# A change to a kernel

A Trainium2 kernel in Tile for eight cores. Each change is traced through the code before it is run; then its result is given, and at the end why.

## The inputs

From the reference program:

~~~python
D_MODEL = 1024
BATCH = 1
SEQ = 512
DEPTH = 2
N_HEADS = 16
HEAD_DIM = D_MODEL // N_HEADS
N_KV_HEADS = 4
GROUP = N_HEADS // N_KV_HEADS
ROT_DIM = HEAD_DIM // 4
ROPE_THETA = 500000.0
WINDOW = 128
BLOCK = 128
CONV_WIDTH = D_MODEL
CONV_K = 3
D_FF = -(-8 * D_MODEL // (3 * 256)) * 256
Q_W = N_HEADS * HEAD_DIM
KV_W = N_KV_HEADS * HEAD_DIM
IN_COLS = Q_W + 2 * KV_W + 3 * CONV_WIDTH + 2 * D_MODEL
RMS_EPS = 1e-6
NEG_INF = -1e30
kernel_name = "hybrid_gated_swa_shortconv_encoder"
_drawn_inputs = setup_float32
def setup_float32(seed: int = 0) -> dict:
    key = jax.random.key(0)
    ks = jax.random.split(key, 16)
    f32 = jnp.float32
    def nrm(k, shape, fan_in):
        return jax.random.normal(k, shape, f32) * (fan_in ** -0.5)
    def gain(k):
        return 1.0 + 0.05 * jax.random.normal(k, (DEPTH, D_MODEL), f32)
    return {
        "x": jax.random.normal(ks[0], (BATCH, SEQ, D_MODEL), f32),
        "g_pre_mix": gain(ks[1]),
        "w_in": nrm(ks[2], (DEPTH, D_MODEL, IN_COLS), D_MODEL),
        "attn_sink": 0.5 * jax.random.normal(ks[3], (DEPTH, N_HEADS), f32),
        "conv_w": nrm(ks[4], (DEPTH, CONV_K, CONV_WIDTH), CONV_K),
        "w_attn_proj": nrm(ks[5], (DEPTH, Q_W, D_MODEL), Q_W),
        "w_conv_proj": nrm(ks[6], (DEPTH, CONV_WIDTH, D_MODEL), CONV_WIDTH),
        "w_out": nrm(ks[7], (DEPTH, D_MODEL, D_MODEL), D_MODEL),
        "g_post_mix": gain(ks[8]),
        "g_pre_ffn": gain(ks[9]),
        "w_gate": nrm(ks[10], (DEPTH, D_MODEL, D_FF), D_MODEL),
        "w_up": nrm(ks[11], (DEPTH, D_MODEL, D_FF), D_MODEL),
        "w_down": nrm(ks[12], (DEPTH, D_FF, D_MODEL), D_FF),
        "g_post_ffn": gain(ks[13]),
    }
def setup_float32(seed=0):
    import zlib
    import numpy as np
    out = dict(_drawn_inputs(seed))
    spreads = {}
    factors = {'attn_sink': 8.0}
    for name, (base, spread) in spreads.items():
        noise = np.random.default_rng([zlib.crc32(name.encode()), seed]).standard_normal(out[name].shape)
        drawn = base * np.exp(spread * noise) if base else spread * noise
        out[name] = __import__('jax').numpy.asarray(drawn.astype(out[name].dtype))
    for name, factor in factors.items():
        out[name] = (out[name] * factor).astype(out[name].dtype)
    return out
def setup_inputs():
    return {k: jnp.asarray(v).astype(jnp.bfloat16) for k, v in setup_float32(0).items()}
~~~

## The kernel

This version passes the check below. Parts that the changes do not touch are left out, as marked.

~~~python
import re
import numpy as np
import ml_dtypes
from concourse import bass, mybir
_CORES = ("core_a", "core_b", "hbm")
AF = mybir.ActivationFunctionType
OP = mybir.AluOpType
BF = mybir.dt.bfloat16
F32 = mybir.dt.float32
I32 = mybir.dt.int32
G8 = [list(range(8))]
D = 1024
SEQ = 512
CH = 2
CW = SEQ // CH
NB = CW // 128
EPS = 1e-6
FK = 22
NF = 352
def input_shard_spec():
    c = _CORES
    return {
        "g_post_mix": (None, c),
        "g_pre_ffn": (None, c),
        "g_post_ffn": (None, c),
        "attn_sink": (None, c),
        "conv_w": (None, None, c),
        "w_attn_proj": (None, None, c),
        "w_conv_proj": (None, None, c),
        "w_out": (None, None, c),
        "w_gate": (None, None, c),
        "w_up": (None, None, c),
        "w_down": (None, None, c),
    }
def _consts():
    ident = np.eye(128, dtype=np.float32)
    i = np.arange(128)
    mask_prev = np.where(i[None, :] >= i[:, None], 0.0, -1e30)
    mask_next = np.where(i[None, :] <= i[:, None], 0.0, -1e30)
    swap = np.zeros((128, 128), np.float32)
    for h in range(2):
        for j in range(8):
            a, b = h * 64 + j, h * 64 + j + 8
            swap[a, b] = swap[b, a] = 1.0
    id2 = np.concatenate([np.eye(64), np.eye(64)], axis=1)
    sw2 = np.concatenate([swap[:64, :64], swap[:64, :64]], axis=1)
    dup = np.concatenate([np.concatenate([id2, sw2], axis=1), np.zeros((64, 256))], axis=0)
    return np.concatenate([ident, mask_prev, mask_next, swap, dup], axis=1).astype(ml_dtypes.bfloat16)
def _rope():
    pos = np.arange(SEQ, dtype=np.float32)
    ang = np.stack([pos * np.float32(500000.0 ** (-(2.0 * j) / 16.0)) for j in range(8)])
    cos = np.concatenate([np.cos(ang), np.cos(ang)])
# ... lines 53 to 174 stand in the diff
    ENGINES = ("PE", "DVE", "ACT", "POOL", "SP")
    TICK = 3.4133
# ... lines 177 to 182 stand in the diff
        self.slots = slots
        self.filler = None
    def add(self, name, eng, dur, deps, emit, alloc=None, uses=(), dma=None, follows=()):
        assert name not in self.at, name
        self.at[name] = len(self.ops)
        m = re.match(r"(?:send[a-z]+)?([01i])([01])(.*)", name)
        lead = bool(m) and (m.group(2) == "0" or m.group(3) in self.SHARED)
        choice = dur if isinstance(dur, dict) else {eng: dur}
        self.ops.append(
            dict(
                name=name,
                choice=choice,
                two=isinstance(dur, dict),
                deps=list(deps),
                emit=emit,
                alloc=[] if alloc is None else (alloc if isinstance(alloc, list) else [alloc]),
                uses=list(uses),
                dma=dma,
                follows=list(follows),
                lead=lead,
            )
        )
    def prepare(self):
        ops = self.ops
        n = len(ops)
        self.pred = pred = [[self.at[d] for d in o["deps"]] for o in ops]
        self.maker = maker = {k: i for i, o in enumerate(ops) for _, k in o["alloc"]}
        self.users = {k: 0 for k in maker}
        for i, o in enumerate(ops):
            for k in o["uses"]:
                self.users[k] += 1
                if maker[k] not in pred[i]:
                    pred[i].append(maker[k])
        self.head = [[self.at[d] for d in o["follows"]] for o in ops]
        self.tail = [[] for _ in ops]
        self.succ = [[] for _ in ops]
        for i in range(n):
            for j in pred[i]:
                self.succ[j].append(i)
            for j in self.head[i]:
                self.tail[j].append(i)
        self.prio = prio = [0.0] * n
        left = [len(s) for s in self.succ]
        todo = [i for i in range(n) if not left[i]]
        while todo:
# ... lines 228 to 233 left out
            prio[i] = d + max([prio[j] for j in self.succ[i]], default=0.0)
# ... lines 235 to 238 left out
    def order(self, nudge=()):
        ops, pred, succ, head, tail, maker = self.ops, self.pred, self.succ, self.head, self.tail, self.maker
        n = len(ops)
        prio = [p + self.bias * o["lead"] for p, o in zip(self.prio, ops)]
        for i, d in nudge:
            prio[i] += d
# ... lines 245 to 247 left out
        held = {c: [[0.0, None] for _ in range(k)] for c, k in self.slots.items()}
# ... lines 249 to 251 left out
        fifo = 0.0
        reader = {}
        cols = {}
        streak = {}
        TICK, PHASE = self.TICK, self.PHASE
        def rate(k):
            if k not in streak:
                if cols.get(k - 1, 0.0) >= 3060:
                    streak[k] = rate_streak(k - 1) + 1
                else:
                    streak[k] = 0
            return (0.000833, 0.000417)[1] if streak[k] == 1 else (0.000833 if streak[k] == 0 else 0.000513)
        def rate_streak(k):
            rate(k)
            return streak[k]
        def matmul(t, c):
            while c > 0:
                k = int((t + PHASE) / TICK)
                r = rate(k)
                room = (k + 1) * TICK - PHASE - t
                m = min(c, room / r + 1e-6)
                cols[k] = cols.get(k, 0.0) + m
                t += m * r
                c -= m
            return t
        out = []
        for _ in range(n):
            best = None
            for i, r in ready.items():
                o = ops[i]
                if o["alloc"]:
                    ts = sorted(
                        s[0] for s in held[o["alloc"][0][0]] if s[1] is None or users[s[1]] == 0
                    )
                    if len(ts) < len(o["alloc"]):
                        continue
                    r = max(r, ts[len(o["alloc"]) - 1])
                for e, d in o["choice"].items():
                    f = free[e]
                    t = r if r > f else f
# ... lines 292 to 301 stand in the diff
                gap = t - free["PE"]
                if self.filler and gap > 0.5:
                    f = min(
                        (s for s in held["pz"] if (s[1] is None or users[s[1]] == 0) and s[0] <= free["PE"] + 0.1),
                        key=lambda s: s[0],
                        default=None,
                    )
                    if f is not None:
                        g = free["PE"] + 0.05
                        while True:
                            k = int((g + PHASE) / TICK)
                            if g + 256 * rate(k) > t - 0.15:
                                break
                            out.append((g, n, "PE"))
                            g = matmul(g, 256)
                        f[0] = max(f[0], g)
                free["PE"] = fin = matmul(t, o["choice"][e])
            else:
                free[e] = fin = t + o["choice"][e]
            begun[i] = fin
            x = fin + self.LAT[e]
            if o["dma"] is not None:
                s = max(fifo, t + {"POOL": 0.37, "SP": 1.2}[e])
                fifo = s + o["dma"]
                x = fifo + {"POOL": 0.33, "SP": 0.9}[e]
            end[i] = x
            for c, k in o["alloc"]:
                s = min((s for s in held[c] if s[1] is None or users[s[1]] == 0), key=lambda s: s[0])
                s[0], s[1] = x, k
            for k in o["uses"]:
                users[k] -= 1
                if e != "PE":
                    reader[k] = (e, x)
                for s in held[ops[maker[k]]["alloc"][0][0]]:
                    if s[1] == k:
                        s[0] = max(s[0], x)
            for j in succ[i] + tail[i]:
                missing[j] -= 1
                if not missing[j]:
                    ready[j] = max([end[p] for p in pred[j]] + [begun[p] for p in head[j]])
# ... lines 342 to 349 left out
def kernel(tc, ins, outs):
# ... lines 351 to 355 left out
    plan = Plan({"pz": 3, "ps": 4, "pm": 1})
    add = plan.add
    T = {}
    with (
# ... lines 360 to 363 left out
        tc.psum_pool(name="pm", bufs=1) as pm,
    ):
# ... lines 366 to 372 left out
        def mt(key):
            t = T[key] = pm.tile([128, CW], F32, name="sm")
# ... lines 375 to 392 left out
        gxf = keep.tile([128, 8], F32, name="gxf")
# ... lines 394 to 396 left out
        gt = keep.tile([128, 9], F32, name="gt")
# ... lines 398 to 400 left out
        sink = keep.tile([128, 4], F32, name="sink")
        nsink = keep.tile([128, 4], F32, name="nsink")
        xR = [keep.tile([128, NB, 128], F32R, name=f"xR{c}") for c in range(CH)]
        fill = keep.tile([128, 256], BF, name="fill")
        taps = keep.tile([128, 2, 3, 128], BF, name="taps")
        win = ins["w_in"]
        kvo = (pid // 2) * 64
        col = {
# ... lines 409 to 411 left out
            "cb": pid * 128 + 1536,
            "cc": pid * 128 + 2560,
            "cx": pid * 128 + 3584,
            "ga": pid * 128 + 4608,
            "gb": pid * 128 + 5632,
        }
        W = [dict(), dict()]
        for l in range(2):
            for n in ("q", "kv", "cc", "cx", "cb", "ga", "gb", "w_conv_proj", "w_attn_proj", "w_out"):
# ... lines 421 to 424 left out
        def pieces(l, n, parts):
# ... lines 426 to 431 left out
            if n in col:
                width = 64 if n in ("k", "v") else 128
                t = W[l]["kv"] if width == 64 else W[l][n]
# ... lines 435 to 456 left out
        def load(l, n, after, parts=1, depth=2):
            for i, (dur, dst, s) in enumerate(pieces(l, n, parts)):
# ... lines 459 to 470 left out
                add(name, "SP", 1.2 if name == "load0k0" else 0.38, prev + list(after), emit, dma=dur, follows=load.queue[-1:])
# ... lines 472 to 493 left out
        uniq = {id(b): b for b in bufs.values()}.values()
        with tc.collective(replica_groups=G8, shared_outs=[b[:] for b in uniq], sems=n_sems) as cc:
            sems = list(cc.sems)
            def send_now(dst, src, pattern):
                s = sems.pop(0)
                inc = cc.remote_dma_broadcast_einops(
                    dst, src, remote_sem=s, repeat=pattern, sizes={"a": 16} if "a b" in pattern else None
                )
                return cc.wait_inc(s, inc, acquire=[dst])
# ... lines 503 to 509 left out
            def pe(name, dur, deps, f, **k):
                add(name, "PE", dur, deps, f, **k)
# ... lines 512 to 531 left out
                        w[:].bitcast(I32),
                        T[k + "ms"][:].bitcast(I32),
                        -0.5,
                        float(0x5F3759DF),
                        op0=OP.mult,
                        op1=OP.add,
                    )
                def hh():
                    h = wk(k + "h", [128, NB], F32, "nh" + k[1:])
                    for b in range(NB):
                        w = T[k + "w"][:, b : b + 1]
                        r = V.scalar_tensor_tensor(
                            h[:, b : b + 1], w, T[k + "ms"][:, b : b + 1], w, op0=OP.mult, op1=OP.mult
                        )
                    return r
                def qq():
                    q = wk(k + "q", [128, NB], F32, "nq" + k[1:])
                    return V.scalar_tensor_tensor(
                        q[:], T[k + "h"][:], -10.0 / 3.0, T[k + "h"][:], op0=OP.add, op1=OP.mult
                    )
                def fin():
                    y = wk(k + "y", [128, NB], F32R, "ny" + k[1:])
                    return V.scalar_tensor_tensor(
                        y[:], T[k + "q"][:], 5.0, T[k + "w"][:], op0=OP.add, op1=OP.mult
                    )
                p = k + "r"
                for s, d, f in (("n1", 0.072, seed), ("n3", 0.26, hh), ("n4", 0.072, qq), ("y", 0.072, fin)):
                    dve(k + s, d, [p], f)
                    p = k + s
            def pre_scale(k, recv, square):
                rsqrt(k, recv)
                def bc():
                    p = mt(k + "pb")
                    for b in range(NB):
                        i = PE.matmul(
                            p[:, b * 128 : (b + 1) * 128],
                            T[k + "y"][:, b : b + 1].broadcast_to([128, 128]),
                            identf[:],
                            start=True,
# ... lines 571 to 577 stand in the diff
                    [],
                    lambda: A.activation(wk(k + "R", [128, CW], F32, "R" + k[1:])[:], T[k + "pb"][:], AF.Copy),
                    uses=[k + "pb"],
                )
                if square:
                    act(
                        k + "R2",
                        0.264,
                        [],
                        lambda: A.activation(wk(k + "R2", [128, CW], F32, "RR" + k[1:])[:], T[k + "pb"][:], AF.Square),
                        uses=[k + "pb"],
                    )
            def sums(k, src, scale, depss, n, l, c, uses=()):
                S = T[n, l, c]
                def part(b):
                    def f(e):
                        if e == "ACT":
                            j = wk(f"{k}ja{b}", [128, 128], BF, f"sja{b}")
                            return A.activation(
                                j[:], src()[:, b, :], AF.Square, scale=scale, accum_out=S[:, b, 0:1]
                            )
                        j = wk(f"{k}jd{b}", [128, 128], BF, f"sjd{b}")
                        return V.scalar_tensor_tensor(
                            j[:],
                            src()[:, b, :],
                            scale * scale,
                            src()[:, b, :],
                            op0=OP.mult,
                            op1=OP.mult,
                            accum_out=S[:, b, 0:1],
                        )
                    eng = {"ACT": 0.26} if uses else {"ACT": 0.293, "DVE": 0.263}
                    add(f"{k}s{b}", None, eng, depss[b] + ["sums0"], f, uses=uses)
                for b in range(NB):
                    part(b)
                send(
                    f"send{n}{l}{c}",
                    [k + "s0", k + "s1"],
                    lambda: bufs[n, l, c][:],
# ... lines 617 to 620 left out
            def xpose(k, src, ds, g, n, l, c, idn):
# ... lines 622 to 626 left out
                pe(k + "tr", 385, ds, tr, alloc=("ps", k + "xt"))
                act(
                    k + "xg",
                    0.358,
                    ["gt"],
# ... lines 632 to 635 left out
            def mm(k, bank, half, w, rhs, deps, m=128, parts=2, xd=([], [])):
                step = 8 // parts
                prev = []
                for i in range(parts):
# ... lines 640 to 653 left out
                    name = k if i == parts - 1 else f"{k}_{i}"
                    if i == 0 and half == 0:
                        pe(name, 256 * step, deps + xd[i], f, alloc=("pz", bank))
# ... lines 657 to 659 left out
            def rowmm(k, n_ks, w, rhs, depss):
# ... lines 661 to 663 left out
                for i, (n_k, deps) in enumerate(zip(n_ks, depss)):
# ... lines 665 to 680 left out
                    name = k if k0 == total else f"{k}_{i}"
                    if i == 0:
                        pe(name, 256 * n_k, deps, f, alloc=("pz", k))
# ... lines 684 to 688 left out
            def post(k, l, c, gi, n, nxt, xdep):
# ... lines 690 to 698 left out
                for b in range(NB):
                    def up(b=b):
                        return V.scalar_tensor_tensor(
                            xR[c][:, b, :],
                            T[k + "pg"][:, b, :],
                            T[k + "y"][:, b : b + 1].bitcast(F32),
                            xR[c][:, b, :].bitcast(F32),
# ... lines 706 to 711 left out
                xpose(k2, lambda b: xR[c][:, b, :], [k + "x0", k + "x1"], g, nn, nl, c, identf[:])
                sums(k2, lambda: xR[c][:].bitcast(F32), 8.0 / 3.0 / 32.0, [[k + "x0"], [k + "x1"]], nn + "s", nl, c)
            def final(k, l, c, n_ks, w, rhs, depss):
                S = T["fs", l, c]
                for b in range(NB):
# ... lines 717 to 720 left out
                    for i, (n_k, deps) in enumerate(zip(n_ks, depss)):
# ... lines 722 to 734 left out
                        if i == 0:
                            pe(name, 128 * n_k, deps, f, alloc=("pz", kb + "p"))
# ... lines 737 to 744 left out
                    act(kb + "s", 0.26, ["sums0", kb + "p"], sq, uses=[kb + "p"])
# ... lines 746 to 791 left out
                    dve(kb + "pg", 0.2, ["gpost1", kb + "p", kb + "s"], pg, uses=[kb + "p"])
                    def up(kb=kb, b=b):
                        o = wk(kb + "xo", [128, 128], BF, "xo" + kb[1:])
                        return V.scalar_tensor_tensor(
                            o[:], T[kb + "pg"][:], T[kb + "y"][:], xR[c][:, b, :].bitcast(F32), op0=OP.mult, op1=OP.add
# ... lines 797 to 812 left out
            def gain(n, l):
                i = 8 if n == "pre_mix" else l
                return gt[:, i : i + 1]
# ... lines 816 to 821 left out
            dve("fill0", 0.2, [], ones)
            def act0():
                d = A.dma_start(out=gx[:], in_=ins["g_pre_mix"][0].rearrange("(p k) -> p k", p=128))
                A.activation(wk("act0", [1, 128], BF, "act0")[:], onesb[:], AF.Tanh)
                return d
            act("act0", 2.4, ["fill0"], act0)
# ... lines 828 to 833 left out
            sp("id", 0.1, lambda: SP.dma_start(out=cst[:, 0:128], in_=cdram[:, 0:128]))
            xload(1)
            xload(2)
            dve("init", 0.14, ["id"], lambda: V.tensor_copy(identf[:], ident))
            def sums0():
# ... lines 839 to 843 left out
            dve("sums0", 0.7, [], sums0)
            dve("gxf", 0.08, ["act0"], lambda: V.tensor_copy(gxf[:], gx[:]))
            def g_pe():
                p = mt("pg")
                return PE.matmul(p[:, 0:9], gv[:], ident[0:9, 0:9], start=True, stop=True)
            pe("g_pe", 220, ["gvl0", "gvl1", "gvl2", "id"], g_pe, alloc=("pm", "pg"))
            dve("gt", 0.1, [], lambda: V.tensor_copy(gt[:], T["pg"][:, 0:9]), uses=["pg"])
            def mk_taps():
                for l in range(2):
                    for i in range(3):
                        r = V.tensor_scalar(taps[:, l, i, :], ident, gt[:, 2 + 3 * l + i : 3 + 3 * l + i], None, op0=OP.mult)
                return r
            dve("taps", 1.0, ["gt"], mk_taps)
            for h in range(2):
# ... lines 858 to 866 left out
                pe(f"gp_pe{h}", 470, [f"gpl{h}", "fill0"], gp_pe, alloc=("ps", f"pg{h + 1}"))
# ... lines 868 to 880 left out
            def sk_pe():
                p = mt("psk")
                return PE.matmul(p[:, 0:4], onesb[:], sk1[:], start=True, stop=True)
            pe("sk_pe", 220, ["skl", "fill0"], sk_pe, alloc=("pm", "psk"))
            def sk():
                V.tensor_copy(sink[:], T["psk"][:, 0:4])
                return V.tensor_scalar(nsink[:], T["psk"][:, 0:4], -1.0, None, op0=OP.mult)
            dve("sink", 0.2, [], sk, uses=["psk"])
            def tab0():
                V.memset(tab[:, 0, :], 1.0)
                return V.memset(tab[:, 1, :], 0.0)
            dve("tab0", 0.8, [], tab0)
            load(0, "k", [], 1, 99)
            load(0, "v", [], 1, 99)
            for h in range(2):
                sp(
# ... lines 897 to 901 left out
                    ["tab0"],
# ... lines 903 to 906 left out
            sp("skl", 0.01, lambda: SP.dma_start(
                out=sk1[:], in_=ins["attn_sink"][:, :].flatten().rearrange("(o f) -> o f", o=1)))
            sp("gvl0", 0.01, lambda: SP.dma_start(
                out=gv[2:8, :], in_=ins["conv_w"][:, :, :].rearrange("l k c -> (l k) c")))
            sp("gvl1", 0.01, lambda: SP.dma_start(out=gv[0:2, :], in_=ins["g_pre_ffn"][:, :]))
            sp("gvl2", 0.01, lambda: SP.dma_start(out=gv[8:9, :], in_=ins["g_pre_mix"][1:2, bass.ds(pid * 128, 128)]))
            for c in range(CH):
                for j in range(4):
                    k = f"i{c}t{j}"
                    for b in range(NB):
# ... lines 917 to 929 left out
                        if b == 0:
                            pe(f"{k}_{b}", 256, [x, "id"], tr, alloc=("ps", k))
                        else:
                            pe(f"{k}_{b}", 300, [x, f"{k}_0"], tr, uses=[k])
                    for i in range(2):
                        kk = 2 * j + i
                        def xev(e, kk=kk, i=i, k=k, c=c):
                            s = T[k][:, i * CW : (i + 1) * CW]
                            if e == "ACT":
                                return A.activation(xT[c][:, kk, :], s, AF.Copy, scale=gxf[:, kk : kk + 1])
                            return V.tensor_scalar(xT[c][:, kk, :], s, gxf[:, kk : kk + 1], None, op0=OP.mult)
                        add(f"i{c}e{kk}", None, {"ACT": 0.358, "DVE": 0.39}, ["gxf", f"{k}_1"], xev, uses=[k])
# ... lines 942 to 954 left out
            for n in ("cc", "cx", "cb", "ga", "gb"):
                load(0, n, [], 1, 99 if n in ("cc", "cx") else 4)
# ... lines 957 to 959 left out
            for c in range(CH):
                dve(
                    f"xR{c}",
                    0.2,
                    ["xin"],
                    lambda c=c: V.tensor_copy(xR[c][:], xin[:, c * NB : (c + 1) * NB, :]),
# ... lines 966 to 980 left out
            def layer(l):
                kr, vn, uu = f"{l}kr", f"{l}vn", f"{l}u"
                def shared():
                    wk(kr, [128, SEQ], BF, "kr")
                    wk(vn, [128, 4, 64], BF, "Vn")
                    u = wk(uu, [128, SEQ + 2], BF, "u")
                    V.memset(u[:, 0:1], 0.0)
                    return V.memset(u[:, SEQ + 1 : SEQ + 2], 0.0)
                dve(f"sh{l}", 0.14, ["01osb", "00cw", "01cw"] if l else [], shared)
                for c in range(CH):
                    first_half(l, c, kr, vn, uu)
                for c in range(CH):
                    second_half(l, c)
            def first_half(l, c, kr, vn, uu):
# ... lines 995 to 1000 left out
                for n, bank, half in (
                    ("kv", "b0", 0),
                    ("q", "b0", 1),
                    ("cc", "b1", 0),
                    ("cx", "b1", 1),
                    ("cb", "b2", 0),
                    ("ga", "b3", 0),
                    ("gb", "b3", 1),
                ):
                    w = W[l][n]
                    ld = loaded(l, "k") + loaded(l, "v") if n == "kv" else loaded(l, n)
# ... lines 1012 to 1021 left out
                def R():
                    return T[k + "xR"]
                def qkv():
                    return V.tensor_tensor(
                        wk(k + "qkv", [128, 2, CW], BF, "qkv" + k[1:])[:],
# ... lines 1027 to 1030 left out
                dve(k + "qkv", 0.6, [k + "xR", k + "kv", k + "q"], qkv, uses=[k + "b0"])
                for t, trig in (("rc", cos), ("rs", sin)):
                    dve(
                        k + t,
                        0.335,
                        [k + "qkv"] + (["tab0", "tab1", "tab2"] if l == 0 else []),
                        lambda t=t, trig=trig: V.tensor_tensor(
                            wk(k + t, [128, 2, CW], BF, t + k[1:])[:],
                            T[k + "qkv"][:],
# ... lines 1040 to 1043 left out
                def rot(n, half, m, a, b, dst):
                    def f():
                        p = st(k + n + "p")
                        PE.matmul(p[:, 0:CW], a, T[k + "rc"][0:m, half, :], start=True, stop=False)
                        return PE.matmul(p[:, 0:CW], b, T[k + "rs"][0:m, half, :], start=False, stop=True)
                    pe(k + n + "p", 720 if n == "k" else 512, [k + "rc", k + "rs"] + (["cst"] if l == 0 else []), f, alloc=("ps", k + n + "p"))
# ... lines 1050 to 1054 left out
                rot("k", 0, 64, id2, sw2, lambda: T[kr][:, cs])
                rot("q", 1, 128, ident, swap, lambda: wk(k + "qr", [128, CW], BF, "qr" + k[1:])[:])
                def vt():
                    p = st(k + "vt")
                    for b in range(NB):
                        r = PE.matmul(
                            p[:, b * 64 : (b + 1) * 64],
                            T[k + "qkv"][64:128, 0, b * 128 : (b + 1) * 128],
# ... lines 1063 to 1067 left out
                pe(k + "vt", 128, [k + "qkv"], vt, alloc=("ps", k + "vt"))
                def vnb(e):
                    dst = T[vn][:, c * NB : (c + 1) * NB, :].rearrange("p b d -> p (b d)")
                    if e == "ACT":
                        return A.activation(dst, T[k + "vt"][:, 0:128], AF.Copy)
                    return V.tensor_copy(dst, T[k + "vt"][:, 0:128])
                add(k + "vn", None, {"ACT": 0.16, "DVE": 0.2}, [f"sh{l}"], vnb, uses=[k + "vt"])
# ... lines 1075 to 1082 left out
                ev(
                    "ccr",
                    "cc",
                    [k + "xR2", k + "cx"],
                    lambda: T[k + "xR2"][:],
                    lambda: wk(k + "ccr", [128, CW], BF, "ccr" + k[1:])[:],
                )
                ev(
                    "uu",
                    "cx",
                    [k + "ccr", f"sh{l}"],
                    lambda: T[k + "ccr"][:],
                    lambda: T[uu][:, 1 + c * CW : 1 + (c + 1) * CW],
                )
                ev(
                    "cbr",
                    "cb",
                    [k + "xR"],
                    lambda: R()[:],
                    lambda: wk(k + "cbr", [128, CW], BF, "cbr" + k[1:])[:],
                )
                o = c * CW
                def cw():
                    p = st(k + "cw")
                    for i in range(3):
                        r = PE.matmul(
                            p[:, 0:CW], taps[:, l, i, :], T[uu][:, o + i : o + i + CW], start=(i == 0), stop=(i == 2)
                        )
                    return r
                pe(k + "cw", 768, ["taps", f"{l}0uu", f"{l}1uu"], cw, alloc=("ps", k + "cw"))
                dve(
                    k + "cv",
                    0.335,
                    [k + "cbr"],
                    lambda: V.tensor_tensor(T[k + "cbr"][:], T[k + "cw"][:, 0:CW], T[k + "cbr"][:], op=OP.mult),
                    uses=[k + "cw"],
                )
                send(f"sendv{l}{c}", [k + "cv"], lambda: bufs["v", l, c][:], lambda: T[k + "cbr"][:])
                def gg():
                    t = wk(k + "gg", [128, 2, CW], BF, "gg" + k[1:])
# ... lines 1123 to 1128 left out
                dve(k + "gg", 0.6, [k + "ga", k + "gb", k + "xR"], gg, uses=[k + "b3"])
                act(
                    k + "tg",
                    0.52,
                    [k + "gg"],
                    lambda: A.activation(T[k + "gg"][:], T[k + "gg"][:], AF.Tanh, scale=0.5),
                )
                for b in range(NB):
# ... lines 1137 to 1150 left out
                    def sc(bs=bs, k0=k0, k1=k1, nk=nk, g=g, kb_=kb_):
                        p = [st(f"{kb_}{h}S") for h in range(2)]
                        for h in range(2):
                            hs = slice(h * 64, (h + 1) * 64)
                            r = PE.matmul(
                                p[h][:, 0 : nk * 128],
                                T[k + "qr"][hs, bs],
                                T[kr][hs, k0 * 128 : k1 * 128],
# ... lines 1159 to 1174 left out
                    pe(
                        kb_ + "S",
                        128 * (nk + 2 * (nk - 1)) + 200,
                        [k + "qr"] + [x + "kr" for x in need],
                        sc,
                        alloc=[("ps", f"{kb_}{h}S") for h in range(2)],
# ... lines 1181 to 1204 left out
                    dve(
                        kb_ + "nm",
                        0.08,
                        [f"{kb_}0mx", f"{kb_}1mx", "sink"],
                        lambda kb_=kb_: V.scalar_tensor_tensor(
# ... lines 1210 to 1217 left out
                    dve(
# ... lines 1219 to 1221 left out
                        lambda kb_=kb_: V.tensor_tensor(
                            T[kb_ + "es"][:], T[kb_ + "nm"][:], sink[:, 2 * l : 2 * l + 2], op=OP.add
# ... lines 1224 to 1231 left out
                    dve(
# ... lines 1233 to 1235 left out
                        lambda kb_=kb_: V.tensor_tensor(
# ... lines 1237 to 1245 left out
                    for h in range(2):
# ... lines 1247 to 1260 left out
                        pe(i + "pt", 128 * nk, [i + "dg", i + "P"], ptr, alloc=("ps", i + "pt"))
# ... lines 1262 to 1267 left out
                        def pv(i=i, h=h, bs=bs, k0=k0, nk=nk, first=(b == 0 and h == 0)):
                            if first:
                                st(k + "oT")
                            for j in range(nk):
                                r = PE.matmul(
                                    T[k + "oT"][h * 64 : (h + 1) * 64, bs],
                                    T[vn][:, k0 + j, :],
# ... lines 1275 to 1279 left out
                        d = [i + "PT"] + [x + "vn" for x in need]
                        if b == 0 and h == 0:
                            pe(i + "pv", 128 * nk, d, pv, alloc=("ps", k + "oT"))
                        else:
                            pe(i + "pv", 128 * nk, d + [f"{k}a00pv"], pv, uses=[k + "oT"])
                act(
                    k + "osb",
                    0.264,
                    [f"{k}a{b}{h}pv" for b in range(NB) for h in range(2)],
                    lambda: A.activation(wk(k + "osb", [128, CW], BF, "osb" + k[1:])[:], T[k + "oT"][:, 0:CW], AF.Copy),
                    uses=[k + "oT"],
                )
                send(f"sendo{l}{c}", [k + "osb"], lambda: bufs["o", l, c][:], lambda: T[k + "osb"][:])
            def second_half(l, c):
                k = f"{l}{c}"
                for n, w, m, g in (("zc", "w_conv_proj", "m2", 1), ("za", "w_attn_proj", "m1", 0)):
                    src = bufs["v" if n == "zc" else "o", l, c]
                    mm(
# ... lines 1298 to 1302 left out
                        [f"send{'v' if n == 'zc' else 'o'}{l}{c}"] + loaded(l, w),
                    )
                    dve(
                        k + m,
                        0.335,
                        [k + n, k + "tg"],
                        lambda n=n, m=m, g=g: V.scalar_tensor_tensor(
                            wk(k + m, [128, CW], BF, m + k[1:])[:],
                            T[k + "gg"][:, g, :],
# ... lines 1312 to 1318 left out
                dve(
                    k + "mi",
                    0.2,
                    [k + "m1", k + "m2"],
                    lambda: V.tensor_tensor(
                        T[k + "m1"][:], T[k + "m1"][:], T[k + "m2"][:], op=OP.add
                    ),
                )
                send(f"sendm{l}{c}", [k + "mi"], lambda: bufs["m", l, c][:], lambda: T[k + "m1"][:])
                rowmm(k + "mp", [8], W[l]["w_out"], bufs["m", l, c], [[f"sendm{l}{c}"] + loaded(l, "w_out")])
                xdep = [f"xR{c}"] if l == 0 else []
# ... lines 1330 to 1332 left out
                for j in range(3):
# ... lines 1334 to 1336 left out
                    for half, (n, w) in enumerate((("g", "w_gate"), ("u", "w_up"))):
# ... lines 1338 to 1346 left out
                        dve(
                            kj + n + "r",
                            0.335,
                            [kj + "g", kj + "u", k + "yR"],
                            lambda n=n, kj=kj, m=m: V.tensor_tensor(
                                wk(kj + n + "r", [128, CW], BF, f"f{n}r" + kj[1:])[0:m, :],
                                T[kj + n][0:m, :],
                                T[k + "yR"][0:m, :],
# ... lines 1355 to 1401 left out
                rowmm(k + "fp", [8, 8, 6], W[l]["w_down"], bufs["f", l, c], fd)
                post(k + "f", l, c, 2 + l, "fs", ("x", 1, gain("pre_mix", 1)), [])
            for n in ("k", "v", "q", "cc", "cx", "cb", "ga", "gb"):
# ... lines 1405 to 1411 left out
            def filler():
                if "fill0" not in last:
# ... lines 1414 to 1421 left out
~~~

## The check

Each version is built for the chip and then run in the instruction-level simulator with its race detector on. The run must end, and the outputs must be finite and agree with the reference within bounds. A version can fail by a data race, a semaphore race, a deadlock, NaN or inf, wrong values, a read of memory that it has not written, or a refusal by the build. The simulator fills memory that was never written with NaN and refuses most reads of bytes that still belong to an earlier tile. Tile gives a tile its slot at its first write; tiles of one tag take their slots in the order in which the code first writes them, while other ready work may be reordered; a deadlock over slots is found when the kernel is built.

## Change 1, to the kernel above

~~~diff
--- before.py
+++ after.py
@@ -53,122 +53,27 @@
     sin = np.concatenate([np.sin(ang), -np.sin(ang)])
     return np.concatenate([cos, sin], axis=1).astype(ml_dtypes.bfloat16)
 NUDGE = {
-    "fill0": -20.75, "act0": -10.75, "xrow0": 13, "id": 3.5, "xrow1": 12, "xrow2": 10.5, "init": -1.5,
-    "sums0": -1.25, "gxf": 2.25, "g_pe": 1.75, "gt": 54, "taps": -54, "gp_pe0": -121.25, "gpost0": 9.25,
-    "gp_pe1": -41.75, "gpost1": 22.25, "sk_pe": -6.75, "sink": -4, "tab0": -3, "load0k0": 15.5, "load0v0":
-    9.25, "tab1": -3.5, "tab2": -13.75, "load0q0": 45.5, "xrow3": 17.5, "skl": 5.5, "gvl0": 9.25, "gvl1":
-    9.25, "gvl2": -15, "i0t0_0": -49.5, "i0t0_1": -34.75, "i0e0": 8.75, "i0e1": -94, "i0t1_0": 23.75,
-    "i0t1_1": -0.25, "i0e2": -2.5, "i0e3": -10.25, "i0t2_1": -30.75, "i0e4": -10.25, "i0e5": 0.75, "i0t3_0":
-    1.25, "i0t3_1": 1.5, "i0e6": -7.75, "i0e7": -4.25, "i0s0": 4.5, "i1t0_0": -0.5, "i1t0_1": 4.5, "i1e0":
-    1.75, "i1e1": -39, "i1t1_0": 4.25, "i1t1_1": -0.5, "i1e2": -33, "i1e3": -0.75, "i1t2_0": 18.25, "i1t2_1":
-    49.75, "i1e4": -63.75, "i1e5": -56.75, "i1t3_0": 7, "i1t3_1": 11, "i1e6": -16.75, "i1e7": -2, "i1s0":
-    -33.25, "i1s1": -27, "load0cc0": 32.75, "load0cx0": 25.5, "load0cb0": 0.5, "load0ga0": 7, "load0gb0":
-    -10.25, "xR0": 7.5, "xR1": -1.75, "gpl0": 9, "gpl1": 1.5, "load0w_conv_proj0": 18.5, "load0w_attn_proj0":
-    27.75, "load0w_out0": -12, "load0w_out1": -7.75, "load0w_gate0": 6.5, "load0w_gate1": 6.5, "load0w_gate2":
-    6.5, "load0w_gate3": 23.25, "load0w_up0": 34, "load0w_up1": 7.25, "load0w_up2": 13.25, "load0w_up3": 20.5,
-    "load0w_down0": 52.5, "load0w_down1": 35.5, "load0w_down2": 8.5, "load0w_down3": 46.25, "load0w_down4":
-    14, "load0w_down5": 51.5, "load0w_down6": 6, "load0w_down7": 24.75, "load0w_down8": 8.75, "load0w_down9":
-    -1.25, "load0w_down10": 4.5, "load0w_down11": 5.75, "load0w_down12": 4, "load0w_down13": 32.75,
-    "load0w_down14": -13.5, "load0w_down15": 3, "load1k0": -2, "load1k1": -1.25, "load1v1": -2, "load1q0":
-    15.5, "load1q1": -9.25, "load1q2": 10, "load1q3": 7.75, "load1cc0": -12.25, "load1cc1": 5.75, "load1cc2":
-    -24.25, "load1cc3": 35.25, "load1cx1": -9.25, "load1cx2": -7.75, "load1cx3": -34.5, "load1cb0": -10.75,
-    "load1cb1": -44, "load1cb2": -24.5, "load1ga0": -3.5, "load1ga1": 19.75, "load1ga2": -39.5, "load1ga3":
-    -13, "load1gb0": -4.75, "load1gb1": 0.5, "load1gb2": -9.75, "load1gb3": -30, "load1w_conv_proj0": 10,
-    "load1w_conv_proj1": -10.75, "load1w_attn_proj0": -2.5, "load1w_attn_proj1": -31, "load1w_out0": 4.5,
-    "load1w_out1": 11.75, "load1w_gate0": -2.5, "load1w_gate2": -18.75, "load1w_gate3": -14.25, "load1w_up0":
-    -3.25, "load1w_up2": 3.5, "load1w_down0": -11.25, "load1w_down4": -0.75, "load1w_down5": -14.5,
-    "load1w_down6": 4.25, "load1w_down7": -12.5, "load1w_down8": 18.75, "load1w_down9": -13, "load1w_down10":
-    -43, "load1w_down11": -14.5, "load1w_down12": -36.25, "load1w_down13": 27.25, "load1w_down14": -37.75,
-    "load1w_down15": -10, "sh0": 3.25, "00xn1": 16, "00xn3": 7.25, "00xn4": 30.75, "00xy": -23.25, "00xbc":
-    -8, "00xR": -3.25, "00xR2": 1, "00kv_0": 16.75, "00kv": -3.75, "00q_0": 12.5, "00q": -0.25, "00cc_0":
-    21.75, "00cx_0": -384, "00cx": 9.5, "00cb_0": -3, "00cb": -5.25, "00ga_0": -248.75, "00ga": 4.5, "00gb_0":
-    10.5, "00gb": 3.25, "00qkv": -11.75, "00rc": 0.25, "00rs": -28.5, "00kp": 8, "00kr": 11.5, "00qp": -3.75,
-    "00qr": 0.25, "00vt": 4, "00vn": -17.5, "00ccr": 3.5, "00uu": -26, "00cbr": -3.5, "00cw": -19.75,
-    "sendv00": -6.5, "00tg": 7.5, "00a0S": 84.5, "00a00mx": 7.75, "00a00P": -14.25, "00a01mx": -10.75,
-    "00a01P": -9, "00a0sm": 9.5, "00a0es": -0.5, "00a0den": -11.5, "00a0rec": -4.5, "00a00dg": -46, "00a00pt":
-    0.25, "00a00PT": -18.5, "00a00pv": -12, "00a01dg": -10, "00a01pt": 29.25, "00a01PT": 2, "00a01pv": 4.5,
-    "00a1S": 8.5, "00a10mx": -22, "00a10P": -19.5, "00a11mx": 1.75, "00a11P": -4.5, "00a1nm": -10.25,
-    "00a1sm": 7.25, "00a1es": -2.5, "00a1den": -11, "00a1rec": -3.25, "00a10dg": -1.5, "00a10PT": -11.5,
-    "00a10pv": -10.75, "00a11dg": 8.75, "00a11pt": 4.5, "00a11PT": -18, "00osb": 8.25, "sendo00": -4, "01xr":
-    7.25, "01xn1": 13.5, "01xn3": -4.25, "01xn4": 18, "01xy": -11.25, "01xbc": -1.75, "01xR": -9.5, "01xR2":
-    30, "01kv_0": -16.5, "01kv": -19.5, "01q_0": -12.75, "01q": -8.25, "01cc_0": -215.5, "01cx_0": 10.25,
-    "01cx": 10.75, "01cb_0": 1.5, "01cb": -2, "01ga_0": -137.25, "01gb_0": -49.75, "01gb": -86.5, "01qkv":
-    -28, "01rc": -21.25, "01rs": 11.5, "01kp": 5.75, "01kr": -10.75, "01qp": 1.5, "01qr": -2.25, "01vn": 1.75,
-    "01uu": -9.5, "01cbr": -24, "01cw": -40.25, "01cv": -11.25, "sendv01": -11.5, "01gg": 1.25, "01tg":
-    -69.75, "01a0S": -32.5, "01a00mx": -9, "01a00P": -1.75, "01a01mx": -2.25, "01a01P": -1, "01a0nm": 18.25,
-    "01a0es": -25.25, "01a0den": -9.5, "01a0rec": 3.5, "01a00dg": -8.5, "01a00pt": -58, "01a00PT": -2,
-    "01a00pv": -10.75, "01a01dg": -14, "01a01pt": 37.5, "01a01PT": -7.5, "01a01pv": 5.75, "01a1S": -35.25,
-    "01a10mx": -9.25, "01a10P": -0.75, "01a11mx": 36, "01a11P": -17.25, "01a1nm": 26.75, "01a1sm": 5.75,
-    "01a1es": 21.25, "01a1den": 11.5, "01a10dg": 10.75, "01a10pt": 4.75, "01a10PT": 10.75, "01a10pv": -1,
-    "01a11dg": 2.75, "01a11pt": 13.75, "01a11PT": 38.75, "01a11pv": 15.25, "01osb": 5.25, "sendo01": -46,
-    "00zc_0": -1, "00zc": 36, "00m2": -2, "00za_0": 9.5, "00za": -8.5, "00m1": 7.25, "00mi": 4.75, "sendm00":
-    -12, "00ms0": -41.75, "00ms1": -6.5, "sendms00": -6.75, "00mr": 20.5, "00mn1": 4, "00mn4": -1.75, "00my":
-    3.5, "00mpg": -4.5, "00mx0": 1.25, "00mx1": 69, "00mnxg": -3.5, "sendy00": 6.5, "sendys00": -9.75, "00yr":
-    -22.75, "00yn1": 4.25, "00yn3": 5.25, "00yn4": -23.25, "00yy": 1.75, "00ybc": 20, "00yR": -19, "00j0g_0":
-    4.75, "00j0g": 2, "00j0gr": 10, "00j0u": -27.5, "00j0ur": -33.25, "00j0a": -12, "00j0f": 0.25, "sendf000":
-    -1.75, "00j1g_0": -24, "00j1g": -15.5, "00j1gr": -101.25, "00j1u_0": -71, "00j1u": -3, "00j1ur": 17.25,
-    "00j1t": 9.75, "00j1a": -1.5, "00j1f": 15.25, "sendf001": -15, "00j2g_0": 4.5, "00j2g": -46.75, "00j2gr":
-    -1.75, "00j2u_0": -76.25, "00j2u": 9.25, "00j2ur": 8.25, "00j2t": 16.75, "00j2a": 8.75, "00j2f": 3.75,
-    "sendf002": 18.75, "00fp_0": -28.75, "00fp_1": 24.25, "00fp": -4.25, "00fs0": 4.25, "00fs1": 7.25,
-    "sendfs00": -3.75, "00fr": -3, "00fn1": -27, "00fn3": 10.75, "00fn4": 6.5, "00fy": -2.75, "00fpg": -1.25,
-    "00fx0": 14, "00fx1": 18.25, "00fntr": -10.25, "00fnxg": 10.25, "sendx10": -18.5, "00fns0": 0.25,
-    "00fns1": -16.75, "sendxs10": 20.5, "01zc_0": 13, "01zc": 3.75, "01m2": -7.25, "01za_0": 3.25, "01za":
-    -5.25, "01mi": -7.75, "sendm01": -30.25, "01mp": 10.5, "01ms0": -49.75, "01ms1": 1, "sendms01": -13.5,
-    "01mr": -21.25, "01mn1": -14.75, "01mn3": 5, "01mn4": -20.75, "01my": 22.5, "01mpg": -15, "01mx0": -31.5,
-    "01mx1": 12, "01mnxg": 4.5, "sendy01": -5.5, "01mns0": -9.25, "01mns1": -16.5, "01yr": 0.25, "01yn1":
-    13.75, "01yn3": 8.5, "01yn4": -0.75, "01yy": -0.5, "01ybc": 15, "01yR": -13.75, "01j0g_0": -14.5, "01j0g":
-    -16, "01j0gr": 4.5, "01j0u_0": -1, "01j0u": -25.75, "01j0ur": 4.25, "01j0t": 24.25, "01j0f": -7.25,
-    "sendf010": -14, "01j1g_0": -53.75, "01j1g": -13.75, "01j1gr": 7, "01j1u_0": -13.75, "01j1u": -29.5,
-    "01j1ur": -7.75, "01j1t": 0.5, "01j1a": -6, "01j1f": -9.25, "sendf011": -14, "01j2g_0": 4.25, "01j2g":
-    -21.25, "01j2gr": -6.25, "01j2u_0": -3, "01j2u": -37.5, "01j2ur": 5, "01j2t": 5.5, "01j2a": 10.75,
-    "01j2f": -0.5, "sendf012": -16.75, "01fp_0": -75, "01fp_1": -15.5, "01fp": -22.25, "01fs1": 15.25,
-    "sendfs01": 15.25, "01fr": 38.75, "01fn1": 10.75, "01fn3": 7.75, "01fn4": 0.25, "01fy": 13, "01fpg": -21,
-    "01fx0": -18.75, "01fx1": 1.25, "01fntr": 6.25, "01fnxg": 1.75, "sendx11": 17, "01fns0": 2, "01fns1":
-    1.25, "sendxs11": -25.25, "sh1": -6.25, "10xr": 1, "10xn1": 59.25, "10xn3": 3.25, "10xn4": 2.5, "10xy": 3,
-    "10xbc": -10.25, "10xR": -8.25, "10xR2": -44.25, "10kv_0": -7.25, "10kv": -0.75, "10q_0": -0.25, "10q":
-    38.5, "10cc_0": -44.25, "10cc": 1.75, "10cx_0": 16.25, "10cx": -4.75, "10cb_0": 14.25, "10cb": -1.5,
-    "10ga_0": 2.5, "10ga": -2.75, "10gb_0": -15.75, "10gb": -35.25, "10qkv": 18.75, "10rc": -1, "10rs": 8.25,
-    "10kp": 3.75, "10kr": 4.25, "10qp": -1.5, "10qr": 5.25, "10vn": 0.75, "10ccr": 26.75, "10uu": -1, "10cbr":
-    -2.5, "10cw": 10.5, "10cv": -54.25, "sendv10": 32.75, "10gg": 6.5, "10a0S": 15.25, "10a00mx": 9.75,
-    "10a00P": -5, "10a01mx": -9.5, "10a01P": -22, "10a0nm": -32.25, "10a0sm": 13.75, "10a0es": -27, "10a0den":
-    -4.25, "10a0rec": 21, "10a00dg": -1.25, "10a00pt": -3.5, "10a00PT": 15.25, "10a00pv": -7, "10a01dg": -5.5,
-    "10a01pt": -8, "10a01PT": 5.25, "10a01pv": 3.25, "10a1S": 48, "10a10mx": 1, "10a10P": -24, "10a11mx":
-    -3.5, "10a11P": -3, "10a1nm": -2, "10a1sm": -23.75, "10a1es": 18.25, "10a1den": -4.25, "10a1rec": 6.5,
-    "10a10dg": -4, "10a10pt": 38.25, "10a10PT": 3, "10a10pv": 1.5, "10a11dg": -8, "10a11pt": -7, "10a11PT":
-    -25.75, "10a11pv": -4.25, "10osb": 6.75, "sendo10": -29.25, "11xr": 2.75, "11xn1": 1.5, "11xn4": -20.75,
-    "11xbc": 1.5, "11xR": 11, "11xR2": 5.75, "11kv_0": 6.5, "11cc_0": -2.5, "11cc": -33, "11cx_0": 12.25,
-    "11cx": 7.5, "11cb_0": -15.25, "11cb": 14, "11ga_0": 2.75, "11ga": -31.75, "11gb_0": -34, "11gb": 3.5,
-    "11qkv": 12.75, "11rs": 15.25, "11kp": 11, "11kr": 13, "11qp": -138.25, "11qr": -1.25, "11vt": 2, "11vn":
-    -2.25, "11ccr": 10.5, "11uu": -24.75, "11cbr": 10, "11cw": 14.25, "11cv": -3, "sendv11": -9, "11gg": 7.75,
-    "11tg": -10.5, "11a0S": 7.75, "11a00mx": -3.5, "11a00P": 8.75, "11a01mx": 10.25, "11a01P": -13.25,
-    "11a0nm": -8.25, "11a0sm": 11.25, "11a0es": -0.25, "11a0den": -7.25, "11a0rec": -0.75, "11a00dg": -2.5,
-    "11a00pt": 15, "11a00pv": 3.25, "11a01dg": -3.5, "11a01pt": 3.5, "11a01PT": 7.75, "11a01pv": 22.75,
-    "11a1S": 4.5, "11a10mx": 5.5, "11a10P": 43.25, "11a11mx": 51.25, "11a11P": -27.75, "11a1nm": 2, "11a1sm":
-    5.75, "11a1es": 47.75, "11a1den": -1.25, "11a1rec": 12.75, "11a10pt": 0.25, "11a10PT": 0.5, "11a10pv":
-    15.5, "11a11dg": 17.25, "11a11pt": -1.75, "11a11PT": -6.5, "11a11pv": 7, "11osb": 11.25, "sendo11":
-    -27.75, "10zc_0": 10.5, "10zc": 6.5, "10m2": -22.75, "10za_0": -3.75, "10za": -10.75, "10m1": -9.75,
-    "10mi": 40.75, "sendm10": -27, "10mp": 6.25, "10ms0": -23, "10ms1": -6.5, "sendms10": 9.25, "10mr": -7.75,
-    "10mn1": 9.25, "10mn3": 1.75, "10mn4": -13.75, "10my": -2, "10mpg": -1.25, "10mx0": -0.25, "10mx1": 37.25,
-    "10mntr": 20.75, "10mnxg": 0.75, "10mns0": -25.5, "10mns1": -4.75, "sendys10": 3.75, "10yr": -6.25,
-    "10yn1": -7, "10yn3": -5.75, "10yn4": 30.5, "10yy": -14.25, "10ybc": 6.75, "10yR": -5.5, "10j0g_0": 3,
-    "10j0g": 83, "10j0gr": -0.25, "10j0u_0": -6, "10j0u": -18.5, "10j0ur": -0.5, "10j0t": 13, "10j0a": 13.75,
-    "10j0f": -16.5, "sendf100": -12, "10j1g_0": -12, "10j1g": -14, "10j1gr": -7.5, "10j1u_0": -6.5, "10j1u":
-    -7.75, "10j1t": -2.75, "10j1a": -41.5, "10j1f": -21.25, "sendf101": 9.25, "10j2g_0": -2.75, "10j2g": -6,
-    "10j2gr": 10, "10j2u_0": 24.75, "10j2u": -3.25, "10j2ur": 9.5, "10j2t": -2.25, "10j2a": 5.5, "10j2f": -5,
-    "sendf102": 44, "10fp_0": -104, "10fp_1": -24.25, "10fp": -27.25, "10fs0": -10.75, "10fs1": 0.5,
-    "sendfs10": -31.5, "10fr": -16.75, "10fn1": 5.5, "10fn3": 18, "10fn4": 57.75, "10fy": -5.25, "10fpg":
-    -7.25, "10fx0": -2, "10fx1": 13, "sendout100": -11, "store00": 15.5, "store01": -36.75, "11zc_0": 18,
-    "11m2": 2.75, "11za_0": -1.5, "11za": -7.75, "11m1": 22, "sendm11": -15, "11mp": 7.5, "11ms1": 48.5,
-    "sendms11": -4.75, "11mn1": 17, "11mn3": 17.75, "11mn4": 8, "11my": -3.75, "11mx0": -1.5, "11mx1": 80.75,
-    "11mntr": 71.25, "11mnxg": 8.75, "sendy11": -5.25, "11mns0": -13.25, "11mns1": 8.25, "sendys11": -5,
-    "11yr": -11.25, "11yn1": -22.5, "11yn3": 11.75, "11yn4": 9, "11ybc": 6.75, "11yR": 3, "11j0g_0": 34.25,
-    "11j0g": 4.25, "11j0gr": 51.25, "11j0u_0": -87.75, "11j0u": 17.5, "11j0ur": 26.75, "11j0t": 23, "11j0a":
-    8.5, "11j0f": 11.5, "sendf110": 2.75, "11j1g_0": 38, "11j1g": 57.25, "11j1gr": 4.25, "11j1u_0": 6.75,
-    "11j1u": 25.75, "11j1ur": 35.5, "11j1t": 13.25, "11j1a": 8.75, "11j1f": 27, "sendf111": -23.5, "11j2g_0":
-    -52, "11j2g": 4, "11j2gr": 35.25, "11j2u_0": -25.75, "11j2u": 21, "11j2ur": -120.25, "11j2t": 32.25,
-    "11j2f": 40, "sendf112": 40, "11fp_0": 6.5, "11fp_1": 17.25, "11fp": -21.25, "11fs1": -6.75, "sendfs11":
-    -91, "11fn1": -13.75, "11fn3": -18.75, "11fn4": 12.25, "11fy": -11.25, "11fpg": 12, "11fx0": -36.25,
-    "11fx1": 14, "sendout110": -2.5, "store10": -14.5, "sendout111": 9, "store11": -11.75,
+    "act0": -0.25, "xrow1": -0.75, "gpost1": 1.5, "load0v0": -2.5, "tab1": -2, "i1t2_0": 5.5, "load0cx0":
+    -4.5, "load0ga0": -5.75, "load0w_out1": 2.5, "load0w_up1": 1, "load0w_up3": -3.75, "load0w_down6": -1.5,
+    "load0w_down7": 3.25, "load0w_down9": 4.25, "load1k0": 2.5, "load1k1": 2.5, "load1cc0": -8.25, "load1cx1":
+    -3.75, "load1ga0": -5.75, "load1ga1": -3.75, "load1w_attn_proj0": 2.5, "load1w_up1": -2.25, "00xn1": 0.25,
+    "00cc_0": 3.25, "00vt": 5, "00gg": -0.75, "00a0nm": 3, "00a0rec": 3, "sendo00": 6.25, "01kv": -7.75,
+    "01rs": 2.5, "01gg": -0.75, "01a0rec": 3, "01a00pv": -7, "01a1nm": -3.75, "00m2": 4, "00yR": 0.75,
+    "sendf000": -0.75, "sendfs00": -0.25, "00fntr": -0.5, "sendx10": -10.25, "sendm01": 3.5, "sendys01": 4.75,
+    "01yR": 0.75, "01j1u": 4.5, "01j2g_0": 1.75, "01j2u_0": -0.75, "sendfs01": 1, "01fn1": 3.5, "01fns1":
+    -4.75, "10cc": -1.5, "10ga": -1, "10kp": -2.5, "10a01mx": -2.75, "10a0rec": 3, "10a00PT": 1.75, "10a00pv":
+    2, "10a10pt": 2, "10a11pt": 0.75, "10a11pv": 1, "11xbc": -1, "11cx_0": 4, "11kp": -3.75, "11qr": 1.25,
+    "11cw": -0.75, "11a0S": -5.25, "11a00mx": -5.25, "11a01mx": -5.25, "11a01P": -5.25, "11a0nm": -5.25,
+    "11a0sm": -5.25, "11a0es": -5.25, "11a0den": -5.25, "11a0rec": -2.25, "11a00dg": -5.25, "11a00pt": -5.25,
+    "11a00PT": 1.25, "11a00pv": -5.25, "11a01dg": -5.25, "11a01pt": 2, "11a01PT": -5.25, "11a01pv": -5.75,
+    "11a1S": -5.25, "11a10mx": -5.25, "11a10P": -5.25, "11a11mx": -5.25, "11a11P": -5.25, "11a1nm": -5.25,
+    "11a1sm": -1.25, "11a1es": -5.25, "11a1den": -5.25, "11a1rec": -5.25, "11a10dg": -5.25, "11a10pt": -5.25,
+    "11a10PT": -5.25, "11a10pv": -5.25, "11a11dg": -5.25, "11a11pt": -5.25, "11a11PT": -5.25, "11a11pv":
+    -5.25, "10zc_0": -4, "10zc": 4.25, "10za": 1, "10my": 4.5, "10yr": 3.5, "10ybc": -1, "10j0u_0": 1.5,
+    "10j1g_0": 0.5, "10j1g": -2.25, "10j1u": 0.25, "10j2g_0": -0.75, "sendfs100": -0.25, "sendfs101": -0.25,
+    "11mi": 2.25, "11mx0": 0.75, "11j1g_0": 3.75, "11j1g": -0.5, "11j1u_0": -1.75, "11j1u": -0.5, "11j1ur":
+    -0.5, "sendf111": -8, "11j2u_0": -1, "11j2f": 0.5, "sendfs110": -0.25, "11f0r": -4, "sendfs111": 2.75,
+    "store11": 11.25,
 }
 class Plan:
     LAT = {"PE": 0.2, "DVE": 0.13, "ACT": 0.15, "POOL": 0.13, "SP": 0.0}
@@ -177,6 +82,7 @@
     PHASE = 1.73
     SHARED = "kv kv_0 q q_0 qkv rc rs kp kr vt vn xr xn1 xn3 xn4 xy xbc xR".split()
     bias = 4.0
+    beta = 0.04
     def __init__(self, slots):
         self.ops = []
         self.at = {}
@@ -292,10 +198,10 @@
                     for k in o["uses"]:
                         if k in reader and reader[k][0] != e and reader[k][1] > t:
                             t = reader[k][1]
-                    k = (t, -prio[i], d, i, e)
+                    k = (t - self.beta * prio[i], -prio[i], d, i, e, t)
                     if best is None or k < best:
                         best = k
-            t, _, _, i, e = best
+            _, _, _, i, e, t = best
             o = ops[i]
             del ready[i]
             if e == "PE":
@@ -571,7 +477,7 @@
                             stop=True,
                         )
                     return i
-                pe(k + "bc", 385, [k + "y"], bc, alloc=("pm", k + "pb"))
+                pe(k + "bc", 385, [k + "y", "init"], bc, alloc=("pm", k + "pb"))
                 act(
                     k + "R",
                     0.264,
~~~

### Trace

1. Hunks in order.
 - `NUDGE`: the table of per-op priority offsets is replaced by a shorter one. It touches emission order.
 - `beta = 0.04`: a new class constant of `Plan`.
 - Selection key: `(t, -prio[i], d, i, e)` becomes `(t - self.beta * prio[i], -prio[i], d, i, e, t)`, and the unpacking is changed to match. It touches the order in which ops are emitted, and therefore tile first writes in `pz`, `ps`, `pm` and the work tags, and the order of `sems.pop(0)`.
 - `bc` in `pre_scale`: the dependency `"init"` is added. It concerns `identf`, read by PE.

2. Tuple mechanics. The comparison reaches `i` before `t`, and a pair `(i, e)` occurs once per trip, so no odd comparison arises. `_, _, _, i, e, t = best` has six names for six fields. `t` is still the real start time, so `fin = t + ...` and `matmul(t, c)` receive a time rather than a score. That closes.

3. Can the new key emit a consumer before its producer? An op enters `ready` only when `missing[j]` reaches 0, after every predecessor in `pred` and `head` has been picked. The key only chooses among ready ops. For example, with one op at t=10.0 and prio 100 (score 6.0) and another at t=9.0 and prio 50 (score 7.0), the later-starting op is now picked first. The picks are therefore no longer monotone in t across engines, but on one engine `free[e]` only grows. Lines 342 to 349 are left out. If they keep pick order, that order is topological. If they sort by t, a consumer's t is at least its predecessor's `end`, which is also topological.

4. PE clock model: `rate(k)` caches `streak[k]`, and PE times stay monotone because `f = free["PE"]`. The model affects planned times and, through them, the order of the picks, so where every dependency is declared a poor estimate costs speed rather than values.

5. PSUM slots: `ps` has 4, `pz` 3, `pm` 1. An op with `alloc` is skipped while fewer slots than it needs have `s[1] is None or users[s[1]] == 0`. So when a tile is emitted, every reader of some earlier slot holder has already been emitted. The first trip finds four empty `ps` slots; a middle trip such as `00a0S` needs two free at once through `len(ts) < len(o["alloc"])`; the last layer follows the same test.

6. Can the planner run out of choices? In `pm`, `pg` is released by `gt`, `psk` by `sink`, and `pb` by `R` and `R2`, none of which needs a slot. In `ps`, `oT` is held by each chunk (two slots) while its `pv` ops need `pt`. A `pt` slot is freed by `PT`, and `S` slots by ops on DVE and ACT, so as far as `S` and `pt` alone go the remaining two slots keep turning over. In `pz`, `zc` is held until `m2`, which needs `tg`, then `gg`, then `ga` and `gb` in `b3`, another `pz` slot. Three slots all held by `zc` or `za` before `b3` is allocated would block. `zc` needs `sendv`, which needs its own chunk's `cw`, hence `uu` of both chunks, and a broadcast, whereas `ga_0` needs only the inputs and its weights. The load loop `("cc", "cx", "cb", "ga", "gb")` also asks for `ga` and `gb` in the first layer's projection set. A clash is possible in principle, but no printed line leads to it.

7. The added dependency. `bc` reads `identf[:]` as the moving operand, and `init` writes it by `V.tensor_copy(identf[:], ident)`. Does the name exist? `dve("init", 0.14, ["id"], ...)` is added outside `pre_scale`; `prepare` resolves `self.at[d]` later, after all adds. No cycle forms, since `init` needs only `id`. This dependency closes an ordering hole that a freer order could expose. The other `identf` reader, `xpose`, follows `x0` and `x1`, which go back through `m2`, `tg`, `gg` and `xR` to `bc`, and hence to `init`.

8. Other constant readers that might have relied on the old offsets. `xev` lists `gxf`; `cw` lists `taps`; `xg` lists `gt`; `nm` lists `sink`; `rot` lists `cst` in layer 0; `rc` and `rs` list `tab0..2`; `part` lists `sums0`; `gp_pe` and `sk_pe` list `fill0`; `act0` lists `fill0`. The layer 1 omissions are covered through layer 0. The filler tests `if "fill0" not in last`, so dropping the `fill0` offset does not expose unwritten `fill`.

9. Work tags shared by layers. `u` for layer 1 is written in `sh1`, which depends on `00cw` and `01cw`, its last readers. `kr` and `Vn` of layer 1 follow `sh1` for the `vn` evacuation, which has `01osb`. Is `00osb` missing? `10vn` follows all of chunk 0's layer 0 through `sendo00`. Only `11vn` ahead of `00a..pv`, or `11kr` ahead of `00a..S`, would collide, meaning chunk 1 finishes its whole FFN while chunk 0's attention is unpicked. The `lead` bias of 4 and the longer chain of chunk 0 push against that, and offsets of a few units cannot bridge it. Per-chunk tags such as `gg0` and `cbr0` follow their readers by data flow.

10. Shared banks. `kv` and `q` share `b0`. The allocator is the first part of half 0, and `uses` puts the maker into `pred`. Start flags are in omitted lines and unchanged. The Trainium skill says on the PSUM page that a second `first_mm` clears the bits of an open group. Whether an interleaving could do this cannot be seen. `qkv` waits for both `kv` and `q`, `ccr` for `cx`, and `gg` for `ga` and `gb`, so these reads follow the writes of both halves.

11. Semaphores. `send_now` pops in emission order. The plan is made by plain Python with no core-dependent input visible, so the order is the same on all eight cores, and the number of sends is unchanged. A send's data never depends on a send emitted later, by step 3. Reused receive buffers are separated by later gathers that need every core's result.

12. Offset names such as `"sendfs100"` and `"11f0r"`: the application lines are not printed. They match the per-block naming of `final`, where `kb` carries the block.

13. Weighing: the change reorders among ready ops and adds one true dependency. The riskiest access is the `identf` read in `bc`, closed by `[k + "y", "init"]`. The residual risks are a slot stall in the planner (step 6) and the unguarded `11kr` order (step 9), neither reached by the printed lines. The forecast is a pass.

Verdict before the run: it passes the check (chance of passing: 86 in 100).

### Result

The version passed the check.

## Why change 1 passed

A near version read memory that it had not written, or went out of bounds:

~~~text
concourse.bass_interp.WorkerFailure: Worker process crashed during simulation: 1 (exit code 1), 2 (exit code 1), 3 (exit code 1), 5 (exit code 1), 6 (exit code 1), 7 (exit code 1), 8 (exit code 1)
Worker 1 raised RuntimeError: Attempt to read data for sbuf tensor identf_123 (id: 18) accessed memory that's uninitialized
(The other workers' errors are in this exception's `raised`, and on stderr.)
~~~

From that version to this one:

~~~diff
--- before.py
+++ after.py
@@ -478,5 +478,5 @@
                         )
                     return i
-                pe(k + "bc", 385, [k + "y"], bc, alloc=("pm", k + "pb"))
+                pe(k + "bc", 385, [k + "y", "init"], bc, alloc=("pm", k + "pb"))
                 act(
                     k + "R",
~~~

The place most likely to break is the first use of `identf` on PE. `bc` in `pre_scale` passes `identf[:]` as the moving operand, and its only writer is `dve("init", 0.14, ["id"], lambda: V.tensor_copy(identf[:], ident))`. The plan decides the order in which the instructions are written, and Tile can only order a read after a write that comes earlier in that order. A reader emitted before `init` gets no wait at all.

`bc` used to list only `k + "y"`, the end of the rsqrt chain, and nothing printed in that chain leads back to `init`. The old table carried `"init": -1.5` among offsets that happened to put `init` first. The change drops that entry, which by itself raises `init` by 1.5, but it also scores ops by `t - self.beta * prio[i]`. A `bc` on the long chain can then be picked before `init`, whose priority is low when no long chain follows it: without the new entry, no printed op lists `init`.

The near version differs by this dependency alone, and its run stopped with "Attempt to read data for sbuf tensor identf_123 (id: 18) accessed memory that's uninitialized". The message names the tensor, not the instruction; the one differing line makes `bc` the reader. With `[k + "y", "init"]`, `missing[j]` for `bc` stays above zero until `init` has been picked, on any offsets. The rule comes from the code and the message.

On a chip. No chip run of this version is shown, and a pass in the simulator leaves that open.

The trace in hindsight. The forecast was right. Step 7 decided it: `bc` reads `identf`, `init` writes it, and the new entry makes that order hard; the near run confirms the hole that the step supposed.

Step 6 left a stall in `pz` open in principle. The pass shows that no stall occurred on this order.

Steps 3, 10 and 12 rested on left-out lines, and so did step 11's claim about reused receive buffers. Step 9's doubt over `11kr` was closed by weighing offsets, a guess; the pass settles it for this order only.

To carry over. When a change alters the order in which a planner emits instructions, check for each constant tile that every reader reaches its writer through the declared dependencies, and not merely through priorities that used to put the writer first.
